# A change to a kernel

A Trainium2 kernel in raw Bass. Each change is traced through the code before it is run; then its result is given, and at the end why.

## The inputs

From the reference program:

~~~python
D_MODEL = 1024
BATCH = 1
SEQ = 1024
DEPTH = 2
ML_HEADS = 4
ML_DK = 64
ML_DV = 128
ML_CHUNK = 64
CONV_K = 4
GLA_HEADS = 4
GLA_DK = 64
GLA_DV = 128
GLA_CHUNK = 64
GLA_LOWRANK = 16
GLA_TAU = 16.0
ML_QK_W = ML_HEADS * ML_DK
ML_V_W = ML_HEADS * ML_DV
GLA_QK_W = GLA_HEADS * GLA_DK
GLA_V_W = GLA_HEADS * GLA_DV
AB_SPLITS = (2 * ML_QK_W, ML_V_W, ML_V_W, ML_HEADS, ML_HEADS, GLA_QK_W, GLA_QK_W, GLA_V_W, GLA_V_W, GLA_LOWRANK)
AB_IN = sum(AB_SPLITS)
AB_OUT = ML_V_W + GLA_V_W
SWA_Q_HEADS = 16
SWA_KV_HEADS = 2
SWA_HEAD_DIM = 64
SWA_GROUP = SWA_Q_HEADS // SWA_KV_HEADS
WINDOW = 128
ROT_DIM = SWA_HEAD_DIM // 4
ROPE_THETA = 500000.0
QKV_W = (SWA_Q_HEADS + 2 * SWA_KV_HEADS) * SWA_HEAD_DIM
N_GROUPS = 4
EXPERTS_PER_GROUP = 8
N_EXPERTS = N_GROUPS * EXPERTS_PER_GROUP
TOP_K = 2
D_FF_EXPERT = 512
MOE_BLOCK = 128
EPS = 1e-6
kernel_name = "hybrid_mlstm_gla_swa_hmoe"
F32 = jnp.float32
~~~

The reference program's inputs, by name, type and shape:

~~~text
x: float32 [1, 1024, 1024]
positions: int32 [1, 1024]
mix_norm: float32 [2, 1024]
ffn_norm: float32 [2, 1024]
final_norm: float32 [1024]
ab_w_in: float32 [1, 1024, 3096]
ab_conv_w: float32 [1, 4, 512]
ab_conv_b: float32 [1, 512]
ml_igate_b: float32 [1, 4]
ml_fgate_b: float32 [1, 4]
ml_head_norm: float32 [1, 512]
gla_w_lr_up: float32 [1, 16, 256]
gla_gate_b: float32 [1, 256]
gla_head_norm: float32 [1, 512]
ab_w_out: float32 [1, 1024, 1024]
swa_w_qkv: float32 [1, 1024, 1280]
swa_b_qkv: float32 [1, 1280]
swa_sinks: float32 [1, 16]
swa_w_o: float32 [1, 1024, 1024]
swa_b_o: float32 [1, 1024]
router_group_w: float32 [2, 1024, 4]
router_group_b: float32 [2, 4]
router_expert_w: float32 [2, 1024, 32]
router_expert_b: float32 [2, 32]
expert_w_gate: float32 [2, 32, 1024, 512]
expert_w_up: float32 [2, 32, 1024, 512]
expert_w_down: float32 [2, 32, 512, 1024]
~~~

## The kernel

This version passes the check below. Parts that the changes do not touch are left out, as marked.

~~~python
from contextlib import ExitStack
import concourse.bass as bass
from concourse import mybir
F32 = mybir.dt.float32
F32R = mybir.dt.float32r
I32 = mybir.dt.int32
U32 = mybir.dt.uint32
ALU = mybir.AluOpType
ACT = mybir.ActivationFunctionType
AX = mybir.AxisListType
ds = bass.ds
P = 128
BANK = 512
EPS = 1e-6
NEG = -1e30
# ... lines 16 to 20 left out
Q_HEADS, KV_HEADS, HEAD_DIM, WINDOW = 16, 2, 64, 128
# ... lines 22 to 25 left out
def bc(ap, axis, n):
    a = ap.unsqueeze(axis)
    shape = list(a.shape)
    shape[axis] = n
    return a.broadcast_to(shape)
# ... lines 31 to 59 left out
        self.hot, self.top = mem.sb("hot", [P, 2, 2, N_EXPERTS]), mem.sb("top", [P, 8, 8])
# ... lines 61 to 66 left out
        self.block_hot, self.work = exact[:, 256:768].rearrange("p (k l n) -> p k l n", k=2, l=LEVELS), x[:, 256:320].rearrange("p (k n) -> p k n", k=2)
        self.both, self.before = (exact[:, at:at + 128].rearrange("p (t e) -> p t e", t=4) for at in (768, 896))
        self.made, self.masked = y[:, 0:256], y[:, 256:288]
        self.group_top, self.full = y[:, 288:296], y[:, 318:326]
        self.group_at, self.chosen_at = y[:, 296:304].bitcast(U32), y[:, 304:312].bitcast(U32)
        self.place, self.slot, self.level = (y[:, at:at + 2].bitcast(I32) for at in (312, 314, 316))
# ... lines 73 to 93 left out
        last = v.tensor_scalar(R.before[:, 0], R.hot[:, 0, 0], 0.0, None, ALU.mult)
    else:
        last = v.tensor_tensor(R.before[:, t % 4], R.before[:, (t - 1) % 4].bitcast(F32), R.both[:, (t - 1) % 4].bitcast(F32), ALU.add)
# ... lines 97 to 113 left out
        last = v.scalar_tensor_tensor(R.block_hot[:, k], bc(c["iota"][:, 0:LEVELS], 2, N_EXPERTS), R.level[:, k:k + 1], bc(R.valued[:, k], 1, LEVELS), ALU.is_equal, ALU.mult)
# ... lines 115 to 122 left out
        last = mm(entered, R.slot_hot[:, k], R.block_hot[:, k].rearrange("p l n -> p (l n)"), start=(k == 0), stop=(k == 1))
# ... lines 124 to 155 left out
def experts(nc, keeper, c, A, layer, R, logits, weight, u_rows, y_rows, raw, raw_ready, over, after, ahead):
# ... lines 157 to 161 left out
    with ExitStack() as ctx:
# ... lines 163 to 173 left out
        (last_hi, last_lo), hot = split_tensor(mem, "last", [P, 1024]), mem.sb("hot", [P, 8, P], F32R)
# ... lines 175 to 177 left out
        g_top, g_sum, g_shift, top = mem.sb("g_top", [P, 8]), mem.sb("g_sum", [P, 8]), mem.sb("g_shift", [P, 8, 4]), mem.sb("top", [P, 2, 8])
# ... lines 179 to 262 left out
                    last = nc.tensor.transpose(x_turned[:, k], x_rows[j][:, k * P:(k + 1) * P], c["ident"][:])
# ... lines 264 to 292 left out
                    last = nc.tensor.transpose(hid_turned[:, k], hid[:, k * P:(k + 1) * P], c["ident"][:])
# ... lines 294 to 303 left out
                nc.tensor.transpose(x_turned[:, k % 4], c["ident"][:], c["ident"][:])
# ... lines 305 to 307 left out
                    last = nc.tensor.transpose(x_turned[:, k], x_rows[0][:, k * P:(k + 1) * P], c["ident"][:])
# ... lines 309 to 331 left out
                nc.tensor.transpose(x_turned[:, k % 4], c["ident"][:], c["ident"][:])
            down_of(E - 1, (last_pair, 6))
        def scalar(act):
            def make_hi(unit):
                act.wait_ge(raw_ready[raw_slot(unit)], loaded_count(unit))
                act.wait_ge(unit_done, number(unit) + 1)
                nc.scalar.activation(split[split_slot(unit)][0][:], raw[raw_slot(unit)][:], ACT.Copy).then_inc(hi_ready, 1)
            def x_high(e):
                act.wait_ge(x_turned_s, e + 1)
                nc.scalar.activation(x_hi[:], x_turned[:], ACT.Copy).then_inc(x_hi_s, 1)
# ... lines 342 to 345 left out
            def hid_high(e):
                act.wait_ge(hid_turned_s, e + 2)
                nc.scalar.activation(hid_hi[:], hid_turned[:], ACT.Copy).then_inc(hid_hi_s, 1)
            def copy_y(e, j, down_unit):
                act.wait_ge(unit_done, done_count(down_unit))
                act.wait_ge(y_free, e + 1)
                nc.scalar.activation(y[j][:], y_out[:], ACT.Copy).then_inc(y_copied, 1)
# ... lines 353 to 355 left out
            nc.scalar.activation(top[:, 1], top[:, 1], ACT.Exp).then_inc(powered, 1)
            for half, (turned, done) in enumerate(((first_turned, first_hi), (x_turned_s, x_hi_s))):
                act.wait_ge(turned, 1)
                nc.scalar.activation(x_hi[:, 4 * half:4 * half + 4], x_turned[:, 4 * half:4 * half + 4], ACT.Copy).then_inc(done, 1)
# ... lines 360 to 389 left out
            for cols in row_halves:
                nc.scalar.activation(last_hi[:, cols], y_out[:, cols], ACT.Copy, scale=w_slot[:] if weighted else 1.0).then_inc(last_hi_made, 1)
# ... lines 392 to 394 left out
        def vector(dve):
# ... lines 396 to 418 left out
            v.tensor_tensor(g_shift[:], logits[:, :, 0:4], bc(g_top[:], 2, 4), ALU.subtract).then_inc(shifted, 1)
# ... lines 420 to 445 left out
                v.tensor_tensor(last_parts[:].rearrange("p (t n) -> p t n", t=8), bc(c["ident"][:], 1, 8), bc(w_last[:], 2, P), ALU.mult)\
# ... lines 447 to 490 left out
        def multiply_last(t, outs, first, halves=(0, 1)):
# ... lines 492 to 511 left out
def experts_over(nc, keeper, c, A, layer, R, u_rows, y_rows):
# ... lines 513 to 516 left out
    with ExitStack() as ctx:
        mem = Memory(nc, ctx, f"over{layer}", keeper)
        mem.sb("first", [P, 3 * 2048])
        x_rows, x_cols = mem.sb("x_rows", [P, 1024]), mem.sb("x_cols", [P, 8, P])
        silu, hid, y = mem.sb("silu", [P, BANK]), mem.sb("hid", [P, BANK]), mem.sb("y", [P, 1024])
        up, hid_cols = mem.sb("up", [P, 8, BANK]), mem.sb("hid_cols", [P, 4, P])
        mem.sb("pad", [P, 7 * BANK])
        gate, down = mem.sb("gate", [P, 8, BANK]), mem.sb("down", [P, 4, 1024])
# ... lines 525 to 529 left out
        def each_block(engine, body, first=None, last=None):
# ... lines 531 to 567 left out
        def tensor(pe):
            pe.sem_inc(s["y_made"], 1)
            def body(b, e):
                pe.wait_ge(s["gathered"], 16 * b + 16)
                for k in range(8):
                    last = nc.tensor.transpose(x_turned[:, k], x_rows[:, k * P:(k + 1) * P], c["ident"][:])
# ... lines 574 to 576 left out
                for w, out in ((gate, gate_out), (up, up_out)):
# ... lines 578 to 581 left out
                for k in range(4):
                    last = nc.tensor.transpose(hid_turned[:, k], hid[:, k * P:(k + 1) * P], c["ident"][:])
                last.then_inc(s["hid_turned_"], 1)
                pe.wait_ge(s["hid_cols_"], b + 1)
                for half in range(2):
                    for k in range(4):
                        last = nc.tensor.matmul(y_out[:, half * BANK:(half + 1) * BANK], hid_cols[:, k],
                                                down[:, k, half * BANK:(half + 1) * BANK], start=(k == 0), stop=(k == 3))
                last.then_inc(s["y_made"], 1)
            each_block(pe, body)
        def scalar(act):
            def body(b, e):
# ... lines 594 to 597 left out
                nc.scalar.activation(y[:], y_out[:], ACT.Copy).then_inc(s["y_copied"], 1)
# ... lines 599 to 647 left out
            second.vector(dve)
def make_constants(nc, mem, A):
    c = {}
# ... lines 651 to 657 stand in the diff
        ("gate_bias", [P, 8], F32), ("sinks", [P, Q_HEADS], F32),
        ("lr_up", [LR_LOW + LOWRANK + 1, GLA_HEADS * DK], F32), ("router_b", [P, 2, ROUTED], F32),
    ):
# ... lines 661 to 666 left out
    for name, src, n in params:
        row_loads.append((slice(at, at + n), src.rearrange("(k p) -> k p", p=P)))
# ... lines 669 to 672 left out
    loads = [
# ... lines 674 to 676 left out
        (c["lr_up"][0:LOWRANK, :], A["gla_w_lr_up"][0]),
        (c["lr_up"][LR_LOW:LR_LOW + LOWRANK, :], A["gla_w_lr_up"][0]),
        (c["lr_up"][LR_LOW + LOWRANK:LR_LOW + LOWRANK + 1, :], A["gla_gate_b"]),
    ]
    for layer in range(2):
        loads.append((c["router_b"][:, layer, 0:4], broadcast_row(A["router_group_b"][layer], P)))
        loads.append((c["router_b"][:, layer, GROUP_COLS:ROUTED], broadcast_row(A["router_expert_b"][layer], P)))
# ... lines 684 to 690 stand in the diff
    nc.gpsimd.iota(c["token2"][:], pattern=[[2 * P, 8]], base=0, channel_multiplier=2, allow_small_or_imprecise_dtypes=True)
    pool.drain()
    down, up = ([[-1, P]], 1), ([[1, P]], -1)
    for name, (pattern, step), op, fill in (
        ("ident", down, ALU.not_equal, 1.0), ("tri", up, ALU.is_ge, 0.0),
        ("tri_gla", up, ALU.is_ge, 0.0), ("causal_add", down, ALU.is_ge, NEG),
    ):
        nc.gpsimd.affine_select(out=c[name][:], in_=c[name][:], pattern=pattern, compare_op=op, fill=fill,
# ... lines 699 to 707 stand in the diff
    nc.gpsimd.memset(c["tri_gla"][0:GLA_CHUNK, GLA_CHUNK:P], 0.0)
    for group in range(N_GROUPS):
        nc.gpsimd.memset(c["group"][:, PER_GROUP * group:PER_GROUP * (group + 1)], float(group))
# ... lines 711 to 714 left out
def layer0(nc, c, A, h, row_loads, const_loads, logits, router, gate_rows, u_rows, R, raw_ring, ring_ready, ahead):
    T, SLOTS, RAW, UNITS = 8, 3, 3, 9
    with ExitStack() as ctx:
# ... lines 718 to 748 left out
        prob, prob_t = mem.sb("prob", [P, BANK]), mem.sb("prob_t", [P, BANK])
# ... lines 750 to 766 left out
        fabs, lexp, logf, bcum, r, top, m_prev, big_m, carried, m_last = (part_of(64 + 32 * j, 4) for j in range(10))
        neg_m, floor, s_inter, k_weight, decay = (small(x) for x in ("neg_m", "floor", "s_inter", "k_weight", "decay"))
        mean, shift, den, den_intra, inv = (small(x) for x in ("mean", "shift", "den", "den_intra", "inv"))
# ... lines 770 to 772 left out
        root, scale, square = mem.sb("root", [P, T]), mem.sb("scale", [P, T]), c["causal_add"]
        pairs = [mem.ps(f"pair{j}", [P, 1024]) for j in range(4)]
        bank = lambda n: pairs[n // 2][:, (n % 2) * BANK:(n % 2 + 1) * BANK]
        x_turned = [chunks(pairs[2 + j][:]) for j in range(2)]
        EVEN, ODD, C_, AB = (bank(n) for n in (4, 5, 6, 7))
        by_row_half = pairs[2][:].rearrange("p (o w a n) -> p o w a n", o=2, w=2, a=2)
        ml_scores, gla_scores, gla_out = by_row_half[:, :, 0], by_row_half[:, :, 1], by_row_half[:, :, 0]
        chunk_states = [x[:, 256:512] for x in (EVEN, ODD)]
        P_, Q_ = bank(2), bank(3)
# ... lines 782 to 811 left out
        GATES, VALUES, N, GROUPS = 16, 32, 48, 24
        value = lambda t, mixer, a, b: h[:, t, mixer * BANK + a:mixer * BANK + b]
        span = lambda t: slice(P * t, P * (t + 1))
        place = lambda i: (i + 5) % UNITS
        taken_after = lambda n: n if n <= GATES else n - (VALUES - GATES)
        with nc.Block() as block:
            @block.sync
            def _(sp):
# ... lines 820 to 869 left out
                for t in range(T):
# ... lines 871 to 879 left out
                    if t + 3 == T:
                        sp.wait_ge(s["gla_made"], T)
                        sp.wait_ge(s["prob_made"], T)
# ... lines 883 to 887 left out
            def _(pool):
# ... lines 889 to 932 left out
                g.tensor_tensor(router[:], router[:], bc(c["ffn_gain0"], 2, ROUTED), ALU.mult).then_inc(s["router_scaled"], 1)
# ... lines 934 to 941 left out
            def _(pe):
# ... lines 943 to 946 left out
                        nc.tensor.transpose(bank(3)[:, (k % 4) * P:(k % 4 + 1) * P], c["ident"][:], c["ident"][:])
# ... lines 948 to 953 left out
                        last = nc.tensor.transpose(x_turned[t % 2][:, k], rows[t % 2][:, k * P:(k + 1) * P], c["ident"][:])
# ... lines 955 to 1000 left out
                        last = nc.tensor.transpose(if_turned[:, t], small_cols[rows_, span(t)], c["ident"][rows_, rows_])
# ... lines 1002 to 1018 left out
                        last = nc.tensor.transpose(bank(6 + t % 2)[:, span(head)], bc(r[:, t, head], 1, P), c["ident"][:])
# ... lines 1020 to 1029 left out
                def carry(t):
                    pe.wait_ge(s["m_made"], t + 1)
                    pe.wait_ge(s["spread_taken"], T)
                    mm(bank(6)[:, 0:4], c["last_row"][:], carried[:, t], start=True, stop=True).then_inc(s["m_carried"], 1)
                def last_m():
                    pe.wait_ge(s["big_m_made"], 1)
                    mm(bank(7)[:, 0:32], c["last_row"][:], big_m[:].rearrange("p t h -> p (t h)"), start=True, stop=True).then_inc(s["last_made"], 1)
                def scores(t):
# ... lines 1038 to 1051 left out
                    last.then_inc(s["scored"], 1)
                def turn_keys(t):
# ... lines 1054 to 1056 left out
                    else:
                        pe.wait_ge(s["prob_copied"], t)
                    for a in range(2):
                        nc.tensor.transpose(C_[:, a * P:(a + 1) * P], qk[:, 2 + a, span(t)], c["ident"][:])
                    for a in range(2):
                        last = nc.tensor.transpose(C_[:, 256 + a * P:256 + (a + 1) * P], k_end[t % 2][:, a], c["ident"][:])
                    last.then_inc(s["k_turned"], 1)
                def turn_prob(t):
                    pe.wait_ge(s["prob_made"], t + 1)
                    pe.wait_ge(s["k_end_copied"], t + 1)
                    for j in range(4):
                        last = nc.tensor.transpose(C_[:, j * P:(j + 1) * P], prob[:, j * P:(j + 1) * P], c["ident"][:])
                    last.then_inc(s["prob_turned"], 1)
# ... lines 1070 to 1099 left out
                def ml_intra(t):
                    pe.wait_ge(s["prob_copied"], t + 1)
# ... lines 1102 to 1123 left out
                def turn_out(u, half):
# ... lines 1125 to 1127 left out
                    if u == MIXED:
                        if half == 0:
                            pe.wait_ge(s["prob_copied"], T)
# ... lines 1131 to 1141 left out
                        last = nc.tensor.transpose(out_bank(u, half)[:, (k % 4) * P:(k % 4 + 1) * P], h[:, u, k * P:(k + 1) * P], c["ident"][:])
# ... lines 1143 to 1175 left out
                        last = nc.tensor.transpose(row_bank(u, half)[:, (k % 4) * P:(k % 4 + 1) * P], h[:, u, k * P:(k + 1) * P], c["ident"][:])
# ... lines 1177 to 1253 left out
                        nc.tensor.transpose(ODD[:, (k % 4) * P:(k % 4 + 1) * P], c["ident"][:], c["ident"][:])
# ... lines 1255 to 1293 left out
                nc.tensor.transpose(bank(0)[:, 0:60], channel_rows, c["ident"][0:60, 0:60]).then_inc(s["by_channel_turned"], 1)
# ... lines 1295 to 1334 left out
            def _(act):
# ... lines 1336 to 1339 left out
                def x_root(t):
# ... lines 1341 to 1343 left out
                    a.activation(root[:, t:t + 1], c["sums"][:, t:t + 1], ACT.Sqrt, bias=c["eps"][:], scale=1.0 / 1024).then_inc(s["rooted"], 1)
                def u_high(t):
                    act.wait_ge(s["turned_u"], t + 1)
                    a.activation(u_hi[:, t], x_turned[t % 2], ACT.Copy).then_inc(s["u_hi_made"], 1)
                def unit_high(i):
# ... lines 1349 to 1356 left out
                    a.activation(unit_hi[:, place(i)], raw[i % RAW][:], ACT.Copy, scale=c["mix_gain0"][:, i % 8:i % 8 + 1]).then_inc(s["unit_hi_made"], 1)
                def copy_small(half):
# ... lines 1359 to 1362 left out
                    for rows_ in (slice(0, LR_LOW + LOWRANK), slice(IF_HIGH, IF_LOW + 8)):
                        a.activation(small_cols[rows_, half * BANK:(half + 1) * BANK], x[rows_], ACT.Copy).then_inc(s["small_copied"], 1)
# ... lines 1365 to 1370 left out
                def decays(i):
# ... lines 1372 to 1376 left out
                    a.activation(g_exp[:, pair, 8 * half:8 * half + 8], bank(4 + i % 2).rearrange("p (c t) -> p c t", t=GLA_CHUNK)[:, :, GLA_CHUNK - 1],
                                 ACT.Exp).then_inc(s["sums_taken"], 1)
# ... lines 1379 to 1415 left out
                a.activation(lexp[:], lexp[:], ACT.Ln, bias=1.0).then_inc(s["gates_log"], 1)
                a.activation(z_log, z_log, ACT.Ln, bias=1.0).then_inc(s["z_logged"], 1)
# ... lines 1418 to 1452 left out
                def copy_k_end(t):
# ... lines 1454 to 1456 left out
                    a.activation(k_end_rows[:], C_[:, 256:512], ACT.Copy).then_inc(s["k_end_copied"], 1)
                def copy_prob(t):
                    act.wait_ge(s["prob_turned"], t + 1)
                    if t >= 1:
                        act.wait_ge(s["ml_made"], t)
                    a.activation(prob_t[:], C_, ACT.Copy).then_inc(s["prob_copied"], 1)
                def w_high(k):
                    act.wait_ge(w_ready[k], 16)
                    a.activation(w_hi[:, k], w_raw[:, k], ACT.Copy, scale=c["y_gain"][:, k:k + 1]).then_inc(s["w_hi_made"], 1)
# ... lines 1466 to 1472 left out
                def copy_gla(t):
                    act.wait_ge(s["gla_made"], t + 1)
                    a.activation(value(t, 1, 0, BANK).rearrange("p (a o d) -> p o a d", a=2, o=2), gla_out, ACT.Copy).then_inc(s["gla_copied"], 1)
                    act.drain()
                def squares(t):
# ... lines 1478 to 1481 left out
                    for head in range(4):
                        a.activation(square[:], value(t, 0, head * DV, (head + 1) * DV), ACT.Square, bias=shift[:, t, head:head + 1],
                                     accum_out=spread[:, t, head:head + 1])
                        act.drain()
                    a.activation(rstd[:, t], spread[:, t], ACT.Sqrt, bias=c["eps"][:], scale=1.0 / DV).then_inc(s["spread_done"], 1)
# ... lines 1487 to 1496 left out
                def out_high(u, half):
# ... lines 1498 to 1500 left out
                    a.activation(o_hi[:, 4 * half:4 * half + 4], chunks(out_bank(u, half)), ACT.Copy).then_inc(s["o_hi_made"], 1)
                def h_root(u):
# ... lines 1503 to 1505 left out
                    a.activation(root[:, u:u + 1], c["sums"][:, u:u + 1], ACT.Sqrt, bias=c["eps"][:], scale=1.0 / 1024).then_inc(s["h_rooted"], 1)
                def router_cols(u, half):
# ... lines 1508 to 1510 left out
                    a.activation(r_cols[:, 4 * half:4 * half + 4], chunks(row_bank(u, half)), ACT.Copy).then_inc(s["r_cols_made"], 1)
                def scale_last_rows():
# ... lines 1513 to 1515 left out
                    a.activation(rows_b, rows_b, ACT.Copy, scale=scale[:, T - 1:T]).then_inc(s["last_rows_scaled"], 1)
# ... lines 1517 to 1562 left out
                for u in range(2):
                    act.wait_ge(ring_ready[u], 16)
                    a.activation(ahead.w_hi[u][:], raw_ring[u][:], ACT.Copy).then_inc(ahead.hi_ready, 1)
            @block.vector
            def _(dve):
# ... lines 1568 to 1605 left out
                def mask_r(t):
                    dve.wait_ge(s["spread_made"], t + 1)
                    v.tensor_tensor(shifted[:, t], heads(bank(6 + t % 2)), bc(c["causal_add"][:], 1, 4), ALU.add).then_inc(s["spread_taken"], 1)
# ... lines 1609 to 1733 left out
                def weighted_keys(t):
# ... lines 1735 to 1737 left out
                    by_head = lambda x: x.rearrange("p (h d) -> p h d", h=4)
                    v.scalar_tensor_tensor(by_head(k_rows[:]), by_head(C_[:, 0:256]), DK ** -0.5, bc(k_weight[:, t], 2, DK), ALU.mult, ALU.mult)\
                        .then_inc(s["k_rows_made"], 1)
                def probabilities(t):
                    dve.wait_ge(s["scored"], t + 1)
                    dve.wait_ge(s["shift_made"], t + 1)
                    if t >= 1:
                        dve.wait_ge(s["prob_turned"], t)
# ... lines 1746 to 1748 left out
                    last.then_inc(s["prob_made"], 1)
# ... lines 1750 to 1769 left out
                def combine_ml(t):
# ... lines 1771 to 1787 left out
                    v.reciprocal(inv[:, t], den[:, t]).then_inc(s["comb_made"], 1)
# ... lines 1789 to 1839 left out
                    last = v.scalar_tensor_tensor(logits[:, u], logits_at(u), scale[:, u:u + 1], c["router_b"][:, 0], ALU.mult, ALU.add)
# ... lines 1841 to 1942 left out
def layer1(nc, keeper, before, c, A, h, weight, y_rows, logits, router, u_rows, R, raw_ring, ring_ready, S, ahead):
    n_q, n_kv, half = Q_HEADS * HEAD_DIM, KV_HEADS * HEAD_DIM, ROT // 2
    n_qk, n_heads = n_q + n_kv, Q_HEADS + KV_HEADS
    GROUPS, PER, T = 4, 4, 8
    LAST = GROUPS * T
    OUT = PER * HEAD_DIM
    W_O_HIGH_AT = {1: (0, 1), 2: (2, 3), 3: (4, 5), 4: (6, 7)}
    W_O_LOW_AT = {1: (0,), 2: (1, 2), 3: (3, 4), 4: (5, 6), 5: (7,)}
    with ExitStack() as ctx:
# ... lines 1952 to 1954 left out
            first.sb("before", [P, 5 * 2048])
            o_hi, o_lo = split_tensor(first, "o", [P, 8, P])
        with ExitStack() as under:
            first = Memory(nc, under, "l1v", keeper)
            first.sb("before", [P, 4 * 2048])
            kv_first = first.sb("kv_first", [P, 1024], F32R)
            first.sb("bias", [P, 1024])
# ... lines 1962 to 1980 left out
        with ExitStack() as under:
            first = Memory(nc, under, "l1s", keeper)
            split_work = [first.sb(f"work{j}", [P, 1024], F32R) for j in range(7)]
        work = [mem.sb(f"work{j}", [P, 1024]) for j in range(7)]
        work, split_work = [[x[n] for n in (3, 4, 0, 5, 6, 1, 2)] for x in (work, split_work)]
# ... lines 1986 to 1990 left out
        root, scale, neg_sinks = mem.sb("root", [P, T]), mem.sb("scale", [P, T]), mem.sb("neg_sinks", [P, Q_HEADS])
        top, neg_top, total, sink_part = ([mem.sb(f"{x}{j}", [P, PER]) for j in range(3)] for x in ("top", "neg_top", "total", "sink_part"))
        newton = mem.sb("newton", [P, 1])
        inv = [mem.sb(f"inv{j}", [P, PER]) for j in range(3)]
# ... lines 1995 to 2005 stand in the diff
        wide = [mem.ps(f"wide{j}", [P, 3 * BANK]) for j in range(2)]
        proj = [w[:, 0:2 * BANK] for w in wide]
        k_turn = [w[:, n_qk + n_kv:n_qk + n_kv + P] for w in wide]
        scores, out, product, Q_ = wide[0][:, 0:2 * BANK], wide[0][:, 2 * BANK:], wide[1][:, 0:2 * BANK], wide[1][:, 2 * BANK:]
        four = lambda x: x.rearrange("p (k n) -> p k n", k=4)
        row_bank = lambda u, half: Q_ if u < T - 2 else scores[:, half * BANK:(half + 1) * BANK]
        logits_at = lambda u: Q_[:, 0:ROUTED] if u < T - 2 else turned[:, 4 * (u - T + 2), 0:ROUTED]
        ranks_at = lambda t: Q_[:, 64:64 + N_EXPERTS] if t < T - 2 else out[:, 64:64 + N_EXPERTS] if t < T - 1 else turned[:, 0, 64:64 + N_EXPERTS]
        entered_at = lambda t: (out if t in (T - 3, T - 1) else Q_)[:, 128:128 + TABLE]
        counted = product[:, 0:N_EXPERTS]
# ... lines 2016 to 2022 stand in the diff
        w_ready, y_ready, stored = ([mem.sem(f"{n}{j}") for j in range(k)] for n, k in (("w_ready", 4), ("y_ready", 4), ("stored", 3)))
        w_in, w_o = A["swa_w_qkv"][0].rearrange("(k p) n -> p k n", p=P), A["swa_w_o"][0].rearrange("(k p) n -> p k n", p=P)
# ... lines 2025 to 2031 left out
        y.insert(1, [work[0][:], work[2][:]])
        y_slot = lambda t: 0 if t == 0 else 1 + (t - 1) % 3
        squares = lambda t: bias_o if t == 0 else y[y_slot(t)][0] if t < 4 else work[0][:]
        def w_high(act, u):
            act.wait_ge(w_ready[u], 16)
            before.until_last_unit(act, 4 + u // 2)
            for k in (2 * u, 2 * u + 1):
                last = nc.scalar.activation(w_hi[:, k], w_in_raw[u][:, k % 2], ACT.Copy, scale=c["mix_gain1"][:, k:k + 1])
# ... lines 2040 to 2059 left out
        def vector_early(dve):
# ... lines 2061 to 2076 left out
            v.tensor_scalar(neg_sinks[:], c["sinks"][:], -1.0, None, ALU.mult)
# ... lines 2078 to 2136 left out
        def gpsimd(pool):
# ... lines 2138 to 2171 left out
            g.tensor_tensor(router[:], router[:], bc(c["ffn_gain1"], 2, ROUTED), ALU.mult).then_inc(s["router_scaled"], 1)
# ... lines 2173 to 2195 left out
        def tensor(pe):
# ... lines 2197 to 2200 left out
                        last = nc.tensor.transpose(turned[:, k], h[:, 0, k * P:(k + 1) * P], c["ident"][:])
                    last.then_inc(s[signal], 1)
            def turn_u(t):
                pe.wait_ge(s["combined"], t + 1)
                pe.wait_ge(s["lo_made"], t)
                for k in range(8):
                    last = nc.tensor.transpose(turned[:, k], h[:, t, k * P:(k + 1) * P], c["ident"][:])
                last.then_inc(s["u_turned"], 1)
            def split_product(out_cols, hi, lo, w_done, part=range(8)):
                for k in part:
                    if w_done is not None:
                        pe.wait_ge(s["w_split"], w_done + k // 2)
                    for b in range(2):
                        cols = slice(b * BANK, (b + 1) * BANK)
# ... lines 2215 to 2256 left out
            def turn_first_queries():
                pe.wait_ge(s["lo_made"], T)
                for k in range(8):
                    last = nc.tensor.transpose(turned[:, k], q[:, 0, k * P:(k + 1) * P], c["ident"][:])
                last.then_inc(s["q_turned"], 1)
            def turn_k(t, dst):
# ... lines 2263 to 2265 left out
                nc.tensor.transpose(dst, q[:, t, n_q:n_qk], c["ident"][:]).then_inc(s["k_turned"], 1)
            def score(G):
                n, g = G // GROUPS, G % GROUPS
                if G == 0:
                    pe.wait_ge(s["taken"], 2 * (T - 1))
                else:
                    pe.wait_ge(s["masked_made"], G)
                if n == 0:
                    pe.wait_ge(s["q_copied"], 1)
                else:
                    pe.wait_ge(s["q_next"], G - GROUPS + 1)
                pe.wait_ge(s["keys_made"], n + 1)
                blocks = range(0 if n else 1, 2)
                for i in range(2):
                    for odd in range(2):
                        part = slice(HEAD_DIM * odd, HEAD_DIM * (odd + 1))
                        at = (2 * odd + i) * 2 * P
                        last = nc.tensor.matmul(scores[:, at + blocks[0] * P:at + 2 * P], q_cols[n % 2][part, 2 * g + i], keys[part, g // 2, n + blocks[0]:n + 2],
# ... lines 2284 to 2303 stand in the diff
                    pe.wait_ge(s["keys_made"], T - 1)
                else:
                    pe.wait_ge(s["o_lo_made"], G)
                    if G <= LAST - GROUPS:
# ... lines 2308 to 2316 stand in the diff
                if n < T - 1:
                    pe.wait_ge(s["rotated"], n + 2)
                    for i in range(2):
                        last = nc.tensor.transpose(out[:, OUT + i * P:OUT + (i + 1) * P], q[:, n + 1, (2 * g + i) * P:(2 * g + i + 1) * P],
                                                   c["ident"][:])
                last.then_inc(s["out_ready"], 1)
            def project_out(u, b, first, end):
                hi, lo = o_halves[u % 2]
                cols = slice(b * BANK, (b + 1) * BANK)
                for k in range(first, end):
                    if k % 2 == 0 and b == 0:
                        pe.wait_ge(s["o_lo_made"], GROUPS * u + k // 2 + 1)
# ... lines 2329 to 2338 left out
            def turn_rows(u, half):
# ... lines 2340 to 2347 left out
                elif u == T - 2:
                    pe.wait_ge(s["masked_made"], LAST)
# ... lines 2350 to 2352 left out
                for k in range(4 * half, 4 * half + 4):
                    last = nc.tensor.transpose(dst[:, (k % 4) * P:(k % 4 + 1) * P], h[:, u, k * P:(k + 1) * P], c["ident"][:])
                last.then_inc(s["r_turned"], 1)
            def route_product(u, part=range(8)):
# ... lines 2357 to 2363 stand in the diff
                    last = nc.tensor.matmul(logits_at(u), r_cols[:, k], router[:, k], start=(k == 0), stop=(k == 7))
                if k == 7:
                    last.then_inc(s["r_made"], 1)
# ... lines 2367 to 2369 left out
            def enter(t):
                pe.wait_ge(s["marked"], t + 1)
                if t == T - 3:
                    pe.wait_ge(s["o_lo_made"], LAST)
                    pe.wait_ge(s["q_next"], LAST - GROUPS)
                enter_tokens(nc.tensor.matmul, R, entered_at(t)).then_inc(s["entered"], 1)
            def count():
                nc.tensor.matmul(counted, c["ones_exact"][:], R.both[:, (T - 1) % 4], start=True, stop=False)
                nc.tensor.matmul(counted, c["ones_exact"][:], R.before[:, (T - 1) % 4], start=False, stop=True).then_inc(s["counted"], 1)
# ... lines 2379 to 2385 stand in the diff
                if w >= 0 and (g, late) == (0, 0):
                    turn_rows(w, 0)
                if w >= 0 and (g, late) == (2, 0):
# ... lines 2389 to 2393 left out
                if u >= 0:
                    first, end = (units if u else first_units)[g, late]
# ... lines 2396 to 2429 left out
            def early_turns(n):
                for k in range(n):
                    nc.tensor.transpose(spare[:, (k % 4) * P:(k % 4 + 1) * P], c["ident"][:], c["ident"][:])
# ... lines 2433 to 2446 left out
            for n in range(T):
                for g in range(GROUPS):
                    G = GROUPS * n + g
                    if 1 < G < LAST - 2:
# ... lines 2451 to 2463 left out
        def scalar(act):
            a = nc.scalar
            def root_of(t):
# ... lines 2467 to 2469 left out
                a.activation(squares(t), h[:, t], ACT.Square, accum_out=c["sums"][:, t:t + 1])
                act.drain()
                a.activation(root[:, t:t + 1], c["sums"][:, t:t + 1], ACT.Sqrt, bias=c["eps"][:], scale=1.0 / 1024).then_inc(s["rooted"], 1)
            def u_high(t):
                act.wait_ge(s["u_turned"], t + 1)
                if t >= 2:
                    act.wait_ge(s["qkv_made"], t - 1)
                a.activation(u_hi[t % 2], turned[:], ACT.Copy).then_inc(s["hi_made"], 1)
            def w_o_high(k):
# ... lines 2479 to 2507 stand in the diff
                if n >= 2 and g == 0:
                    act.wait_ge(s["o_made"], 2 * (n - 1))
                a.activation(o_halves[n % 2][0][:, 2 * g:2 * g + 2], out[:, 0:2 * P].rearrange("p (k q) -> p k q", k=2), ACT.Copy).then_inc(s["o_hi_made"], 1)
            def next_queries(G):
                n, g = G // GROUPS, G % GROUPS
                if G == 0:
                    act.wait_ge(s["qkv_made"], T)
                a.activation(q_cols[(n + 1) % 2][:, 2 * g:2 * g + 2], out[:, OUT:BANK].rearrange("p (k q) -> p k q", k=2), ACT.Copy).then_inc(s["q_next"], 1)
            def h_squares(u):
                act.wait_ge(s["h_made"], 2 * u + 2)
                a.activation(r_rows[u] if u + 1 < T else work[0][:], h[:, u], ACT.Square, accum_out=c["sums"][:, u:u + 1]).then_inc(s["h_squared"], 1)
            def router_cols(u, half):
# ... lines 2520 to 2524 left out
                a.activation(r_cols[:, 4 * half:4 * half + 4], four(row_bank(u, half)), ACT.Copy).then_inc(s["r_cols_made"], 1)
            def scale_last_rows():
# ... lines 2527 to 2529 left out
                a.activation(rows_b, rows_b, ACT.Copy, scale=scale[:, T - 1:T]).then_inc(s["last_rows_scaled"], 1)
            w_high(act, 2)
            for half, done, signal in ((0, "half_turned", "half_hi"), (1, "u_turned", "hi_made")):
                part = slice(4 * half, 4 * half + 4)
                act.wait_ge(s[done], 1)
                a.activation(u_hi[0][:, part], turned[:, part], ACT.Copy).then_inc(s[signal], 1)
            w_high(act, 3)
            act.wait_ge(s["kv_ready"], 16)
            for k in range(8):
                last = a.activation(kv_hi(k), w_kv[:, k], ACT.Copy, scale=c["mix_gain1"][:, k:k + 1])
# ... lines 2540 to 2542 left out
                root_of(t)
                u_high(t)
# ... lines 2545 to 2559 stand in the diff
                    w_o_high(W_O_HIGH_AT[G][0])
                out_high(G)
                if G < LAST - GROUPS:
# ... lines 2563 to 2570 stand in the diff
                    w_o_high(W_O_HIGH_AT[G][1])
            for u in (T - 2, T - 1):
                router_cols(u, 0)
                h_squares(u)
                act.drain()
                a.activation(root[:, u:u + 1], c["sums"][:, u:u + 1], ACT.Sqrt, bias=c["eps"][:], scale=1.0 / 1024).then_inc(s["h_rooted"], 1)
# ... lines 2577 to 2579 left out
            for u in range(2):
                act.wait_ge(ring_ready[u], 16)
                a.activation(ahead.w_hi[u][:], raw_ring[u][:], ACT.Copy).then_inc(ahead.hi_ready, 1)
        def vector(dve):
# ... lines 2584 to 2597 left out
            def last_in():
                dve.drain()
                for half, signal in enumerate(("half_in", "combined")):
                    cols = slice(half * BANK, (half + 1) * BANK)
# ... lines 2602 to 2610 left out
            def first_low():
                dve.wait_ge(s["combined"], 1)
                for half, done, signal in ((0, "half_hi", "half_lo"), (1, "hi_made", "lo_made")):
                    part = slice(4 * half, 4 * half + 4)
                    dve.wait_ge(s[done], 1)
                    v.tensor_tensor(u_lo[0][:, part], turned[:, part], u_hi[0][:, part].bitcast(F32), ALU.subtract).then_inc(s[signal], 1)
            def u_low(t):
                dve.wait_ge(s["hi_made"], t + 1)
                v.tensor_tensor(u_lo[t % 2], turned[:], u_hi[t % 2].bitcast(F32), ALU.subtract).then_inc(s["lo_made"], 1)
# ... lines 2620 to 2626 left out
            def store_keys(t, src):
                dve.wait_ge(s["k_turned"], t + 1)
                for kv in range(KV_HEADS):
                    for odd in range(2):
# ... lines 2631 to 2662 stand in the diff
                if n < T - 1:
                    dve.wait_ge(s["q_next"], G + 1)
                else:
                    dve.wait_ge(s["o_hi_made"], G + 1)
                v.tensor_tensor(lo[:, 2 * g:2 * g + 2], out[:, 0:2 * P].rearrange("p (k q) -> p k q", k=2), hi[:, 2 * g:2 * g + 2].bitcast(F32), ALU.subtract).then_inc(s["o_lo_made"], 1)
            def residual(u, b):
                part = slice(b * BANK, (b + 1) * BANK)
# ... lines 2670 to 2690 left out
            def take_logits(u, t_ranked, t_entered):
# ... lines 2692 to 2697 left out
                last = v.scalar_tensor_tensor(logits[:, u], logits_at(u), scale[:, u:u + 1], c["router_b"][:, 1], ALU.mult, ALU.add)
# ... lines 2699 to 2742 left out
            store_keys(T - 2, k_turn[0])
            mask(1)
            denominators(0)
# ... lines 2746 to 2752 stand in the diff
                    mask(2)
# ... lines 2754 to 2761 stand in the diff
                    store_keys(T - 1, k_turn[1])
                if g == 0 and w >= 0:
                    residual(w, 1)
# ... lines 2765 to 2783 left out
            out_low(LAST - 1)
# ... lines 2785 to 2816 left out
def finish(nc, keeper, before, c, A, h, weight, y_rows, out, S):
    T, ACC, both = 8, 4, (2, 4, 6)
    with ExitStack() as ctx:
# ... lines 2820 to 2822 left out
        scale, root = mem.sb("scale", [P, T]), mem.sb("root", [P, T])
# ... lines 2824 to 2851 left out
                        nc.tensor.transpose(acc[3][:, at:at + P], c["ident"][:], c["ident"][:])
# ... lines 2853 to 2877 left out
        def scalar(act):
            for t in range(T):
# ... lines 2880 to 2882 left out
                nc.scalar.activation(root[:, t:t + 1], c["sums"][:, t:t + 1], ACT.Sqrt, bias=c["eps"][:], scale=1.0 / 1024).then_inc(rooted, 1)
        def vector(dve):
# ... lines 2885 to 2892 left out
            def normed(t):
# ... lines 2894 to 2953 left out
~~~

## The check

Each version is built for the chip and then run in the instruction-level simulator with its race detector on. The run must end, and the outputs must be finite and agree with the reference within bounds. A version can fail by a data race, a semaphore race, a deadlock, NaN or inf, wrong values, a read of memory that it has not written, or a refusal by the build. The simulator fills memory that was never written with NaN and refuses most reads of bytes that still belong to an earlier tile.

## Change 1, to the kernel above

~~~diff
--- before.py
+++ after.py
@@ -651,7 +651,7 @@
     for name, shape, dt in (
         ("ident", [P, P], F32), ("tri", [P, P], F32), ("tri_strict", [P, P], F32R), ("ones_exact", [P, P], F32R),
         ("tri_gla", [P, P], F32), ("causal_add", [P, P], F32), ("last_row", [P, P], F32),
-        ("swa_add", [P, 2, P], F32),
+        ("band", [P, 2, P], F32),
         ("iota", [P, P], F32), ("token2", [P, 8], F32), ("eps", [P, 1], F32), ("sums", [P, 8], F32),
         ("group", [P, N_EXPERTS], F32), ("value", [P, 2, 8], F32), ("limits", [P, LEVELS + 1], F32),
         ("by_channel", [P, 60], F32),
@@ -684,7 +684,7 @@
     return c, row_loads, loads
 def fill_patterns(nc, c, pool, router):
     for name, value in (("ident", 0.0), ("eps", EPS), ("ones_exact", 1.0), ("tri", 1.0), ("tri_gla", 1.0 / GLA_TAU),
-                        ("causal_add", 0.0), ("last_row", 0.0), ("swa_add", 0.0), ("lr_up", 0.0), ("router_b", NEG)):
+                        ("causal_add", 0.0), ("last_row", 0.0), ("band", 1.0), ("lr_up", 0.0), ("router_b", NEG)):
         nc.gpsimd.memset(c[name][:].bitcast(F32), value)
     nc.gpsimd.memset(router[:, :, 4:GROUP_COLS], 0.0)
     nc.gpsimd.iota(c["iota"][:], pattern=[[1, P]], base=0, channel_multiplier=0, allow_small_or_imprecise_dtypes=True)
@@ -699,9 +699,9 @@
                                 base=0, channel_multiplier=step)
     nc.gpsimd.affine_select(out=c["last_row"][:], in_=c["last_row"][:], pattern=[[0, P]], compare_op=ALU.is_gt,
                             fill=1.0, base=P - 1, channel_multiplier=-1)
-    for slot, (pattern, step), op in ((0, up, ALU.is_gt), (1, down, ALU.is_ge)):
-        part = c["swa_add"][:, slot]
-        nc.gpsimd.affine_select(out=part, in_=part, pattern=pattern, compare_op=op, fill=NEG,
+    for slot, (pattern, step), op in ((0, down, ALU.is_gt), (1, up, ALU.is_ge)):
+        part = c["band"][:, slot]
+        nc.gpsimd.affine_select(out=part, in_=part, pattern=pattern, compare_op=op, fill=0.0,
                                 base=0, channel_multiplier=step)
     pool.drain()
     nc.gpsimd.tensor_tensor(c["tri_strict"][:], c["tri"][:], c["ident"][:], ALU.subtract)
@@ -1995,11 +1995,13 @@
         R.scratch(work[6][:], split_work[6][:], turning[:, 0:384])
         chunks = lambda x: x.rearrange("p (k n) -> p k n", k=8)
         heads4 = lambda x: x.rearrange("p (h b n) -> p h b n", h=PER, b=2)
+        by_head = lambda x: x.rearrange("p (h n) -> p h n", h=PER)
         kv_high = [x.rearrange("p (k n) -> p k n", k=4) for x in (kv_first[:], split_work[1][:])]
         kv_hi, kv_lo = lambda k: kv_high[k // 4][:, k % 4], lambda k: kv_low[:, k]
         u_hi, u_lo = ([chunks(split_work[first + 2 * j][:]) for j in range(2)] for first in (3, 4))
         q_cols, prob_t = [chunks(work[j][:]) for j in range(2)], work[2][:]
-        masked = [work[n][:] for n in (3, 4, 5)]
+        masked = [work[n][:, 0:BANK] for n in (3, 4, 5)]
+        turned_at = lambda G: turned[:, PER * (G % 2):PER * (G % 2 + 1)]
         r_rows = [q[:, t + 2, 0:1024] for t in range(5)] + [raw_ring[4][:, 0:1024], late[:, 1], late[:, 2]]
         r_cols = chunks(bias_o)
         turned = mem.ps("turned", [P, 8, P])
@@ -2016,7 +2018,7 @@
         names = ("pos_ready", "bias_ready", "bias_o_ready", "kv_ready", "router_ready", "gain_ready", "reduced", "sines", "tables",
                  "rows_in", "last_in", "half_in", "half_turned", "half_hi", "half_lo", "combined", "rooted", "u_turned", "hi_made", "lo_made", "kv_hi_made", "kv_lo_made", "w_hi_made", "w_split",
                  "qkv_made", "taken", "rotated", "h_biased", "k_turned", "keys_made", "q_turned", "q_copied",
-                 "scored", "masked_made", "tops_made", "prob_made", "inv_made", "even_normed", "odd_normed", "early_turned", "early_copied", "prob_turned", "prob_copied", "out_ready", "q_next",
+                 "scored", "own_copied", "masked_made", "tops_made", "prob_made", "inv_made", "normed", "prob_turned", "prev_made", "own_made", "out_ready", "q_next",
                  "o_hi_made", "o_lo_made", "o_made", "h_made", "h_squared", "h_rooted", "h_scaled", "r_rows_made", "r_turned", "r_cols_made",
                  "r_made", "router_scaled", "last_gained", "last_rows_scaled", "logits_made", "chosen", "ranked", "marked", "entered", "counted")
         s = {n: mem.sem(n) for n in names}
@@ -2284,20 +2286,14 @@
                                                 start=True, stop=True)
                 last.then_inc(s["scored"], 1)
             def turn(G):
-                n = G // GROUPS
-                pe.wait_ge(s["even_normed"], G + 1)
-                pe.wait_ge(s["odd_normed"], G + 1)
+                pe.wait_ge(s["normed"], G + 1)
                 if G == 0:
                     pe.wait_ge(s["q_copied"], 1)
-                p_of = heads4(masked[G % 3])
-                for b in range(0 if n else 1, 2):
-                    if b == 0 and G > GROUPS:
-                        pe.wait_ge(s["early_copied"], G - GROUPS)
-                    if b == 1 and G > 0:
-                        pe.wait_ge(s["prob_copied"], G)
-                    for i in range(PER):
-                        last = nc.tensor.transpose(turned[:, PER * b + i], p_of[:, i, b], c["ident"][:])
-                    last.then_inc(s["prob_turned" if b else "early_turned"], 1)
+                if G > 1:
+                    pe.wait_ge(s["own_made"], G - 1)
+                for i in range(PER):
+                    last = nc.tensor.transpose(turned_at(G)[:, i], by_head(masked[G % 3])[:, i], c["ident"][:])
+                last.then_inc(s["prob_turned"], 1)
             def weigh(G):
                 n, g = G // GROUPS, G % GROUPS
                 if G == 0:
@@ -2308,9 +2304,9 @@
                         pe.wait_ge(s["q_next"], G)
                 for b in range(0 if n else 1, 2):
                     if b == 0:
-                        pe.wait_ge(s["early_copied"], G - GROUPS + 1)
+                        pe.wait_ge(s["prev_made"], G - GROUPS + 1)
                     else:
-                        pe.wait_ge(s["prob_copied"], G + 1)
+                        pe.wait_ge(s["own_made"], G + 1)
                     for odd in range(2):
                         last = nc.tensor.matmul(out[HEAD_DIM * odd:HEAD_DIM * (odd + 1), 0:2 * P], vals[:, n + b - 1, (g // 2) * HEAD_DIM:(g // 2 + 1) * HEAD_DIM],
                                                 prob_t[:, (PER * b + 2 * odd) * P:(PER * b + 2 * odd + 2) * P], start=(b == 0 or n == 0), stop=(b == 1))
@@ -2357,7 +2353,7 @@
                 if u == 0:
                     pe.wait_ge(s["router_scaled"], 1)
                 if u == T - 2:
-                    pe.wait_ge(s["prob_copied"], LAST)
+                    pe.wait_ge(s["own_made"], LAST)
                 for k in part:
                     if k % 4 == 0:
                         pe.wait_ge(s["r_cols_made"], 2 * u + (2 if u + 1 < T else k // 4 + 1))
@@ -2379,7 +2375,7 @@
             def idle_turns(n):
                 for k in range(n):
                     nc.tensor.transpose(product[:, BANK + (k % 4) * P:BANK + (k % 4 + 1) * P], c["ident"][:], c["ident"][:])
-            units = {(0, 0): (0, 3), (0, 1): (3, 4), (1, 0): (4, 7), (1, 1): (7, 8), (2, 0): (8, 9), (2, 1): (9, 10), (3, 0): (10, 14), (3, 1): (14, 16)}
+            units = {(0, 0): (0, 2), (0, 1): (2, 4), (1, 0): (4, 6), (1, 1): (6, 8), (2, 0): (8, 10), (2, 1): (10, 12), (3, 0): (12, 14), (3, 1): (14, 16)}
             first_units = {(0, 0): (0, 1), (0, 1): (1, 2), (1, 0): (2, 4), (1, 1): (4, 5), (2, 0): (5, 8), (2, 1): (8, 10), (3, 0): (10, 13), (3, 1): (13, 16)}
             def between(n, g, late):
                 u, w = n - 1, n - 2
@@ -2479,29 +2475,23 @@
                 act.wait_ge(w_ready[k // 2], 32)
                 a.activation(w_hi[:, k], w_raw[:, k], ACT.Copy).then_inc(s["w_hi_made"], 1)
             def exponents(G):
-                j, first = G % 3, 0 if G >= GROUPS else P
+                j = G % 3
                 act.wait_ge(s["tops_made"], G + 1)
                 for i in range(PER):
-                    span = slice(i * 2 * P + first, (i + 1) * 2 * P)
-                    a.activation(masked[j][:, span], masked[j][:, span], ACT.Exp, bias=neg_top[j][:, i:i + 1], accum_out=total[j][:, i:i + 1])
+                    own = by_head(masked[j])[:, i]
+                    a.activation(own, own, ACT.Exp, bias=neg_top[j][:, i:i + 1], scale=HEAD_DIM ** -0.5, accum_out=total[j][:, i:i + 1])
                 a.activation(sink_part[j][:], sink_part[j][:], ACT.Exp).then_inc(s["prob_made"], 1)
-            def norm_even(G):
-                j, first = G % 3, 0 if G >= GROUPS else P
+            def norms(G):
+                j = G % 3
                 act.wait_ge(s["inv_made"], G + 1)
-                for i in range(2):
-                    span = slice(i * 2 * P + first, (i + 1) * 2 * P)
-                    last = a.activation(masked[j][:, span], masked[j][:, span], ACT.Copy, scale=inv[j][:, i:i + 1])
-                last.then_inc(s["even_normed"], 1)
-            def copy_turned(G):
-                if G >= 1:
-                    act.wait_ge(s["out_ready"], G)
-                for b in range(0 if G >= GROUPS else 1, 2):
-                    if b == 0:
-                        act.wait_ge(s["early_turned"], G - GROUPS + 1)
-                    else:
-                        act.wait_ge(s["prob_turned"], G + 1)
-                    part = slice(PER * b, PER * (b + 1))
-                    a.activation(prob_t.rearrange("p (k q) -> p k q", q=P)[:, part], turned[:, part], ACT.Copy).then_inc(s["prob_copied" if b else "early_copied"], 1)
+                for i in range(PER):
+                    own = by_head(masked[j])[:, i]
+                    last = a.activation(own, own, ACT.Copy, scale=inv[j][:, i:i + 1])
+                last.then_inc(s["normed"], 1)
+            def copy_own(G):
+                act.wait_ge(s["scored"], G + 1)
+                act.wait_ge(s["prob_turned"], G - 2)
+                a.activation(by_head(masked[G % 3]), heads4(scores)[:, :, 1], ACT.Copy).then_inc(s["own_copied"], 1)
             def out_high(G):
                 n, g = G // GROUPS, G % GROUPS
                 act.wait_ge(s["out_ready"], G + 1)
@@ -2545,15 +2535,16 @@
             act.wait_ge(s["q_turned"], 1)
             a.activation(q_cols[0], turned[:], ACT.Copy).then_inc(s["q_copied"], 1)
             exponents(0)
-            norm_even(0)
+            norms(0)
             exponents(1)
             for G in range(LAST):
                 g, w = G % GROUPS, G // GROUPS - 2
+                if 1 < G < LAST - 2:
+                    copy_own(G + 2)
                 if w >= 0 and g < 2:
                     router_cols(w, g)
-                copy_turned(G)
-                if G == 0:
-                    norm_even(1)
+                if G < LAST - 1:
+                    norms(G + 1)
                 if G == 1:
                     exponents(2)
                 if G in W_O_HIGH_AT:
@@ -2563,8 +2554,6 @@
                     next_queries(G)
                 if 0 < G < LAST - 2:
                     exponents(G + 2)
-                if 0 < G < LAST - 1:
-                    norm_even(G + 1)
                 if w >= 0 and g == 0:
                     h_squares(w)
                 if G in W_O_HIGH_AT:
@@ -2631,32 +2620,36 @@
                         last = v.tensor_copy(keys[HEAD_DIM * odd:HEAD_DIM * (odd + 1), kv, t + 1], src[HEAD_DIM * kv:HEAD_DIM * (kv + 1)])
                 last.then_inc(s["keys_made"], 1)
             def mask(G):
-                g, j, first = G % GROUPS, G % 3, 0 if G >= GROUPS else 1
-                by_head = lambda x: x.rearrange("p (h b k) -> p h b k", h=PER, b=2)[:, :, first:].rearrange("p h b k -> p h (b k)")
-                dve.wait_ge(s["scored"], G + 1)
-                if G >= 3:
-                    dve.wait_ge(s["prob_turned"], G - 2)
-                v.scalar_tensor_tensor(by_head(masked[j]), by_head(scores), HEAD_DIM ** -0.5, bc(c["swa_add"][:, first:].rearrange("p b k -> p (b k)"), 1, PER), ALU.mult, ALU.add)\
-                    .then_inc(s["masked_made"], 1)
+                g, j = G % GROUPS, G % 3
+                if G < GROUPS:
+                    dve.wait_ge(s["scored"], G + 1)
+                    if G >= 3:
+                        dve.wait_ge(s["prob_turned"], G - 2)
+                    v.scalar_tensor_tensor(by_head(masked[j]), bc(c["tri_strict"][:].bitcast(F32), 1, PER), NEG, heads4(scores)[:, :, 1], ALU.mult, ALU.add)\
+                        .then_inc(s["masked_made"], 1)
+                else:
+                    dve.wait_ge(s["own_copied"], G - GROUPS + 1)
+                    v.copy_predicated(by_head(masked[j]), bc(c["tri_strict"][:].bitcast(U32), 1, PER), heads4(scores)[:, :, 0]).then_inc(s["masked_made"], 1)
                 dve.drain()
                 v.tensor_reduce(top[j][:], by_head(masked[j]), AX.X, ALU.max)
                 dve.drain()
                 ordered = lambda x: x[:, PER * g:PER * (g + 1)].rearrange("p (i o) -> p o i", o=2)
                 pairs = lambda x: x[:].rearrange("p (o i) -> p o i", o=2)
-                v.scalar_tensor_tensor(pairs(neg_top[j]), pairs(top[j]), -1.0, ordered(neg_sinks), ALU.mult, ALU.min)
+                v.scalar_tensor_tensor(pairs(neg_top[j]), pairs(top[j]), -HEAD_DIM ** -0.5, ordered(neg_sinks), ALU.mult, ALU.min)
                 dve.drain()
                 v.tensor_tensor(pairs(sink_part[j]), ordered(c["sinks"]), pairs(neg_top[j]), ALU.add).then_inc(s["tops_made"], 1)
             def denominators(G):
-                j, first = G % 3, 0 if G >= GROUPS else P
+                j = G % 3
                 dve.wait_ge(s["prob_made"], G + 1)
                 v.tensor_tensor(inv[j][:], total[j][:], sink_part[j][:], ALU.add)
                 dve.drain()
                 v.reciprocal(inv[j][:], inv[j][:]).then_inc(s["inv_made"], 1)
-                dve.drain()
-                for i in range(2, PER):
-                    span = slice(i * 2 * P + first, (i + 1) * 2 * P)
-                    last = v.tensor_scalar(masked[j][:, span], masked[j][:, span], inv[j][:, i:i + 1], None, ALU.mult)
-                last.then_inc(s["odd_normed"], 1)
+            def band_probs(G):
+                dve.wait_ge(s["prob_turned"], G + 1)
+                if G >= 1:
+                    dve.wait_ge(s["out_ready"], G)
+                for b in range(0 if G >= GROUPS else 1, 2):
+                    v.tensor_tensor(by_head(prob_t[:, b * BANK:(b + 1) * BANK]), turned_at(G), bc(c["band"][:, b], 1, PER), ALU.mult).then_inc(s["own_made" if b else "prev_made"], 1)
             def out_low(G):
                 n, g = G // GROUPS, G % GROUPS
                 hi, lo = o_halves[n % 2]
@@ -2746,7 +2739,10 @@
             for G in range(LAST):
                 n, g = G // GROUPS, G % GROUPS
                 u, w = n - 1, n - 2
-                if G == 0 or G == LAST - 2:
+                if G == 0:
+                    denominators(1)
+                band_probs(G)
+                if 0 < G < LAST - 1:
                     denominators(G + 1)
                 if G == 0:
                     take_qkv(T - 1)
@@ -2754,8 +2750,6 @@
                     mask(3)
                 if 1 < G < LAST - 2:
                     mask(G + 2)
-                if 0 < G < LAST - 2:
-                    denominators(G + 1)
                 if G < LAST - 1:
                     out_low(G)
                 if G == 3:
~~~

### Trace

1. The hunks in order.
- Constants: `swa_add` becomes `band`, still `[P, 2, P]`, filled with 1.0.
- `affine_select`: slot 0 takes `down, is_gt` and slot 1 takes `up, is_ge`, with fill 0.0.
- Layer 1 views: `by_head` and `turned_at` are new, and `masked` shrinks to 512 columns of work 3, 4, 5.
- Semaphores: `own_copied`, `normed`, `prev_made`, `own_made` come in. `even_normed`, `odd_normed`, `early_turned`, `early_copied`, `prob_copied` go out.
- `turn`: four transposes into one half of `turned`.
- `weigh` and `route_product`: they wait on the new names.
- `units`: evenly spread pairs.
- ACT functions: `exponents`, `norms` and `copy_own` replace the old set.
- ACT loop: new order of calls.
- DVE functions: `mask`, `denominators`, `band_probs`.
- DVE loop: new order of calls.

2. Is the band geometry right? `down` gives partition minus free, `up` gives free minus partition. After the transpose the partition is the key and the free index the query. Slot 0 keeps key > query (previous block), and slot 1 keeps query >= key (own block). The old `swa_add`, with query on partitions, kept free > partition for slot 0 and partition >= free for slot 1. These are the same sets, and they are complementary, so one 128-wide row per head holds both.

3. Does `mask` merge them properly? `tri` keeps 1.0 where free >= partition, and `tri_strict` subtracts `ident`, leaving 1.0 where free > partition. For G < 4, `tri_strict * NEG + score` pushes out future keys. For G >= 4 ACT copies the own scores and `copy_predicated` overwrites key > query with `heads4(scores)[:, :, 0]`. As U32, 1.0 is nonzero and +0.0 is zero. Only one tensor input lies in PSUM, which the Trainium skill's PSUM page allows for VectorE. The values agree.

4. Does the scaling survive? Scores are now unscaled in `masked`. `-HEAD_DIM ** -0.5` parses as -(64 ** -0.5) = -0.125, so `neg_top` = min(-0.125·top, -sink). `exponents` uses scale 0.125 with bias `neg_top`. A masked -1e30 becomes about -1.25e29, whose exponential is 0. Consistent.

5. PSUM halves of `turned`: `[P, 8, P]` in fp32 is two banks. `turned_at(0)` is chunks 0 to 3, bank one, and `turned_at(1)` is chunks 4 to 7, bank two. `turn(G)` for G > 1 waits `own_made >= G - 1`, meaning `band_probs(G - 2)` has finished with that half. On G = 2 that is `own_made >= 1`, from `band_probs(0)`. `prev_made` comes from an earlier DVE multiply on the same in-order queue. The reuse is ordered.

6. Counts of `own_copied`: `copy_own(G + 2)` runs for G = 2 to 29, so for groups 4 to 31, 28 times. `mask(4)` waits 1, `mask(17)` waits 14, `mask(31)` waits 28. They match. `copy_own(4)` waits `scored >= 5` and `prob_turned >= 2`, and `masked[1]` was last turned for group 1, whose count is 2. Matches.

7. Does PE overwrite `scores` under the ACT copy? `score(G)` waits `masked_made >= G`, and the DVE increment for groups from 4 on follows its wait on `own_copied`. So the next matmul is behind both readers. `out` is another bank of `wide[0]`.

8. `band_probs(G)` writes `prob_t` after `out_ready >= G`, meaning `weigh(G - 1)` is complete. `weigh(5)` waits `prev_made >= 2` and `own_made >= 6`. `prev_made` rises from group 4 on, so group 5 makes it 2. Matches.

9. Now the ACT order against the DVE order. Before the loop ACT issues `exponents(0)`, `norms(0)`, `exponents(1)`. Each `exponents` adds one to `prob_made`, giving 2. DVE has `mask(1)` and `denominators(0)` visible before its loop, and `inv_made` = 1 after `denominators(0)`, which needs `prob_made >= 1`. `norms(0)` waits `inv_made >= 1` and proceeds.

10. Trip G = 0. ACT: `if G < LAST - 1: norms(G + 1)` is `norms(1)`, waiting `inv_made >= 2`. DVE: `if G == 0: denominators(1)` waits `prob_made >= 2`, which is present, and raises `inv_made` to 2. ACT goes on to `out_high(0)` and `next_queries(0)`. The guard `0 < G` keeps `exponents(G + 2)` out of this trip. So `prob_made` stays 2.

11. Trip G = 1 on ACT, in printed order: `if G < LAST - 1: norms(G + 1)` comes first, then `if G == 1: exponents(2)`. `norms(2)` issues `act.wait_ge(s["inv_made"], 3)`. Who supplies the third increment? `v.reciprocal(...).then_inc(s["inv_made"], 1)` in `denominators(2)`, called on DVE in trip 1 by `if 0 < G < LAST - 1: denominators(G + 1)`. Its first instruction is `dve.wait_ge(s["prob_made"], G + 1)`, here 3.

12. Who supplies the third `prob_made`? Only `exponents(2)`, which stands after `norms(2)` in the same ACT stream. ACT cannot pass its own wait, so `exponents(2)` is never issued. The cycle is ACT `norms(2)` → `inv_made` 3 → DVE `denominators(2)` → `prob_made` 3 → ACT `exponents(2)` behind `norms(2)`.

13. Could an omitted line break the cycle? Old lines 2545 to 2559 are all in the hunk, so no other `exponents(2)` precedes `norms(2)` in the loop, and calls before the loop are printed as 0 and 1. The removed code put `norm_even(G + 1)` for G > 0 after the exponents, and used an early call only for G = 0. That placement kept `exponents(2)` ahead of `norm_even(2)`. The new single call lost it.

14. Would later trips have been sound? At G = 2, `norms(3)` follows `exponents(3)`, which belongs to trip 1 through `0 < G < LAST - 2`. Only group 2 is out of order, but it is reached on every schedule.

15. Remaining places, briefly. `route_product` waits `own_made >= 32`, and `band_probs` runs 32 times. `units` cover 0 to 16 without gap. Whether hidden lines still use a removed name is not printed, and nothing is concluded from it.

16. Weighing: the arithmetic, bands and buffer reuse trace clean. The wait cycle at group 2 depends on no timing and comes before any layer 1 attention output beyond the first groups. The forecast is that ACT stops at `inv_made >= 3`, DVE at `prob_made >= 3`, PE stalls behind them, and the run ends in deadlock.

Verdict before the run: it deadlocks (chance of passing: 3 in 100).

### Result

The version deadlocked.

~~~text
DeadlockException: Deadlock detected!
simulate(): machine quiescent with 19 timeline(s) still parked — deadlock:
  Core 0: DVE waits for ACT, ACT waits for DVE.
  The program has branches, so an instruction said to be still to come may never run.
  Core 0: DVE is stuck at I-10268 (TensorTensor, kernel.py:2644): l1_prob_made (Sem195) is 2 and must b
~~~

## Trying a fix

Steps 11 and 12 found this. The message's `l1_prob_made` at 2 belongs to DVE's wait at line 2644, in `denominators(2)`; its required value is cut off. ACT sits in `norms(2)`. The repair must issue `exponents(2)` first; its `tops_made` comes from DVE's trip 0.

~~~diff
--- before.py
+++ after.py
@@ -2544,8 +2544,8 @@
                 if w >= 0 and g < 2:
                     router_cols(w, g)
+                if G == 1:
+                    exponents(2)
                 if G < LAST - 1:
                     norms(G + 1)
-                if G == 1:
-                    exponents(2)
                 if G in W_O_HIGH_AT:
                     w_o_high(W_O_HIGH_AT[G][0])
~~~

In trip 1 `exponents(2)` raises `prob_made` to 3, `denominators(2)` raises `inv_made` to 3, and `norms(2)` passes. For later groups `exponents(G + 1)` already ran one trip earlier. No count, buffer or increment changes. The remaining risk is a second fault behind the first: `band_probs` now stands at the head of each DVE trip after trip 0, and the order of the left-out routing calls against it is unseen. The printed waits close, so a pass is likely. Chance of passing: 82 in 100.

The patched version passed the check.

The run confirms that the swapped order ends the deadlock and that no second fault lay behind it in the simulator; the patched version was not run on a chip. This cures the fault: no wait, count or increment changes, and no order is added beyond placing `exponents(2)` ahead of `norms(2)` in ACT's stream. Nothing of the change is given up.

## Why change 1 failed

The rule comes from the code: an engine cannot pass its own wait, so an increment that stands later in its stream cannot satisfy that wait, even by way of another engine. Before the change, the late call of `norm_even` kept this order.

A chip would be harmed too: the Trainium skill's page "Debugging Trainium Hangs" names an unsatisfiable set of semaphore waits as a cause of hangs.

The trace in hindsight. The forecast was right. Steps 11 and 12 decided it and hold. Step 13 leaned on the printed hunk for the loop order, and the results bear it out. Step 15 left open whether hidden lines use a removed semaphore name; the version reached the simulator and the patched version passed with only two calls swapped, so that doubt is settled. The arithmetic and buffer checks of steps 2 to 8 are borne out as far as the simulator goes.

To carry over. When a change reorders calls that wait or increment in an engine's unrolled loop, run the first trips by hand, including the specially placed calls, and check that each wait's increment does not depend on a call further down the same engine's stream.
